# Weight-job bookkeeping for the last feed-forward round's down projection, over the seven-product accumulation into the residual tiles

A Trainium2 kernel in Tile, reviewed for correctness before it was run.

## The reference

~~~python
import math
import jax, jax.numpy as jnp
from jax import lax
import numpy as np
D_MODEL = 1024
BATCH = 1
SEQ = 512
DEPTH = 2
N_META = 16
MIX_WIDTH = D_MODEL
FOX_WIDTH = MIX_WIDTH // 2
RET_WIDTH = MIX_WIDTH - FOX_WIDTH
FOX_HEAD_DIM = 64
FOX_HEADS = FOX_WIDTH // FOX_HEAD_DIM
RET_HEADS = 4
RET_HEAD_DIM = RET_WIDTH // RET_HEADS
D_FF = -(-8 * D_MODEL // (3 * 256)) * 256
BLOCK_Q = 128
RET_CHUNK = 128
ROPE_BASE = 10000.0
EPS = 1e-6
FGATE_BIAS_MEAN = 3.0
RET_LOG_GAMMA = tuple(math.log(1.0 - 2.0 ** (-5 - h)) for h in range(RET_HEADS))
IN_SIZES = (FOX_WIDTH, FOX_WIDTH, FOX_WIDTH, FOX_HEADS, RET_WIDTH, RET_WIDTH, RET_WIDTH, RET_WIDTH)
IN_COLS = sum(IN_SIZES)
SPLIT_POINTS = tuple(int(v) for v in np.cumsum(IN_SIZES)[:-1])
kernel_name = "hymba_fox_retnet_hybrid"
def rmsnorm(x, g):
    x32 = x.astype(jnp.float32)
    y = x32 * lax.rsqrt(jnp.mean(x32 * x32, axis=-1, keepdims=True) + EPS)
    return (y * g.astype(jnp.float32)).astype(x.dtype)
def rotate(x, cos, sin):
    half = x.shape[-1] // 2
    x1, x2 = x[..., :half], x[..., half:]
    c = cos[None, :, None, :].astype(x.dtype)
    s = sin[None, :, None, :].astype(x.dtype)
    return jnp.concatenate([x1 * c - x2 * s, x1 * s + x2 * c], axis=-1)
def fox_attention(q, k, v, logf):
    B, L, H, Dh = q.shape
    scale = Dh ** -0.5
    c = jnp.cumsum(logf, axis=1).transpose(0, 2, 1)
    qh = q.transpose(0, 2, 1, 3)
    kh = k.transpose(0, 2, 1, 3)
    vh = v.transpose(0, 2, 1, 3)
    pos = jnp.arange(L)
    def attend(q_blk, c_q, q_pos, k_, v_, c_k, k_pos):
        s = jnp.einsum('bhqd,bhkd->bhqk', q_blk, k_).astype(jnp.float32) * scale
        s = s + c_q[..., :, None] - c_k[..., None, :]
        s = jnp.where(k_pos[None, :] <= q_pos[:, None], s, -jnp.inf)
        p = jax.nn.softmax(s, axis=-1)
        return jnp.einsum('bhqk,bhkd->bhqd', p.astype(v_.dtype), v_)
    meta_out = attend(qh[:, :, :N_META], c[:, :, :N_META], pos[:N_META],
                      kh[:, :, :N_META], vh[:, :, :N_META], c[:, :, :N_META], pos[:N_META])
    n_blk = (L - N_META) // BLOCK_Q
    q_real = qh[:, :, N_META:].reshape(B, H, n_blk, BLOCK_Q, Dh).transpose(2, 0, 1, 3, 4)
    c_real = c[:, :, N_META:].reshape(B, H, n_blk, BLOCK_Q).transpose(2, 0, 1, 3)
    pos_real = pos[N_META:].reshape(n_blk, BLOCK_Q)
    real_out = lax.map(lambda a: attend(a[0], a[1], a[2], kh, vh, c, pos),
                       (q_real, c_real, pos_real))
    real_out = real_out.transpose(1, 2, 0, 3, 4).reshape(B, H, L - N_META, Dh)
    out = jnp.concatenate([meta_out, real_out], axis=2)
    return out.transpose(0, 2, 1, 3)
def retention_chunkwise(q, k, v):
    B, L, H, Dh = q.shape
    log_g = jnp.array(RET_LOG_GAMMA, dtype=jnp.float32)
    def intra(qc, kc, vc, n):
        idx = jnp.arange(n)
        diff = idx[:, None] - idx[None, :]
        dec = jnp.where(diff >= 0,
                        jnp.exp(jnp.maximum(diff, 0)[None].astype(jnp.float32) * log_g[:, None, None]),
                        0.0)
        s = jnp.einsum('bnhd,bmhd->bhnm', qc, kc).astype(jnp.float32) * dec
        return jnp.einsum('bhnm,bmhd->bnhd', s, vc.astype(jnp.float32))
    qm, km, vm = q[:, :N_META], k[:, :N_META], v[:, :N_META]
    o_meta = intra(qm, km, vm, N_META)
    m_idx = jnp.arange(N_META, dtype=jnp.float32)
    k_dec_meta = jnp.exp((N_META - 1 - m_idx)[:, None] * log_g[None, :])
    state0 = jnp.einsum('bmhd,bmhe->bhde', km.astype(jnp.float32) * k_dec_meta[None, :, :, None],
                        vm.astype(jnp.float32))
    C = RET_CHUNK
    n_chunks = (L - N_META) // C
    j_idx = jnp.arange(C, dtype=jnp.float32)
    q_dec = jnp.exp((j_idx + 1.0)[:, None] * log_g[None, :])[None, :, :, None]
    k_dec = jnp.exp((C - 1.0 - j_idx)[:, None] * log_g[None, :])[None, :, :, None]
    chunk_dec = jnp.exp(C * log_g)[None, :, None, None]
    def to_chunks(t):
        return t[:, N_META:].reshape(B, n_chunks, C, H, Dh).transpose(1, 0, 2, 3, 4)
    def step(state, xs):
        qc, kc, vc = xs
        o = intra(qc, kc, vc, C) + jnp.einsum('bjhd,bhde->bjhe', qc.astype(jnp.float32) * q_dec, state)
        state = chunk_dec * state + jnp.einsum('bjhd,bjhe->bhde', kc.astype(jnp.float32) * k_dec,
                                               vc.astype(jnp.float32))
        return state, o
    _, o_real = lax.scan(step, state0, (to_chunks(q), to_chunks(k), to_chunks(v)))
    o_real = o_real.transpose(1, 0, 2, 3, 4).reshape(B, L - N_META, H, Dh)
    return jnp.concatenate([o_meta, o_real], axis=1)
def head_groupnorm(o, g):
    mu = jnp.mean(o, axis=-1, keepdims=True)
    var = jnp.mean(jnp.square(o - mu), axis=-1, keepdims=True)
    y = (o - mu) * lax.rsqrt(var + EPS)
    B, L, H, Dh = o.shape
    return y.reshape(B, L, H * Dh) * g.astype(jnp.float32)
def hybrid_layer(h, attn_norm_g, w_in, b_fgate, ret_gn_g, w_out,
                 ffn_norm_g, w_gate, w_up, w_down, cos, sin):
    B, L, _ = h.shape
    xn = rmsnorm(h, attn_norm_g)
    proj = jnp.einsum('bld,dc->blc', xn, w_in)
    fq, fk, fv, flog, rq, rk, rv, rg = jnp.split(proj, SPLIT_POINTS, axis=-1)
    logf = jax.nn.log_sigmoid(flog.astype(jnp.float32) + b_fgate.astype(jnp.float32))
    fshape = (B, L, FOX_HEADS, FOX_HEAD_DIM)
    fox_out = fox_attention(fq.reshape(fshape), fk.reshape(fshape), fv.reshape(fshape), logf)
    fox_out = fox_out.reshape(B, L, FOX_WIDTH)
    rshape = (B, L, RET_HEADS, RET_HEAD_DIM)
    rq_ = rotate(rq.reshape(rshape), cos, sin)
    rk_ = rotate(rk.reshape(rshape), cos, sin) * (RET_HEAD_DIM ** -0.5)
    ret = retention_chunkwise(rq_, rk_, rv.reshape(rshape))
    ret = head_groupnorm(ret, ret_gn_g).astype(h.dtype)
    ret_out = jax.nn.silu(rg) * ret
    mix = jnp.concatenate([fox_out, ret_out], axis=-1)
    h = h + jnp.einsum('blc,cd->bld', mix, w_out)
    hn = rmsnorm(h, ffn_norm_g)
    ff = jax.nn.silu(jnp.einsum('bld,df->blf', hn, w_gate)) * jnp.einsum('bld,df->blf', hn, w_up)
    return h + jnp.einsum('blf,fd->bld', ff, w_down)
def setup_inputs(seed: int = 0) -> dict:
    key = jax.random.key(seed)
    ks = jax.random.split(key, 12)
    f32 = jnp.float32
    x = jax.random.normal(ks[0], (BATCH, SEQ, D_MODEL), f32)
    meta_tokens = jax.random.normal(ks[1], (N_META, D_MODEL), f32)
    attn_norm = 1.0 + 0.02 * jax.random.normal(ks[2], (DEPTH, D_MODEL), f32)
    w_in = jax.random.normal(ks[3], (DEPTH, D_MODEL, IN_COLS), f32) * D_MODEL ** -0.5
    b_fgate = FGATE_BIAS_MEAN + 0.5 * jax.random.normal(ks[4], (DEPTH, FOX_HEADS), f32)
    ret_gn = 1.0 + 0.02 * jax.random.normal(ks[5], (DEPTH, RET_WIDTH), f32)
    w_out = jax.random.normal(ks[6], (DEPTH, MIX_WIDTH, D_MODEL), f32) * MIX_WIDTH ** -0.5
    ffn_norm = 1.0 + 0.02 * jax.random.normal(ks[7], (DEPTH, D_MODEL), f32)
    w_gate = jax.random.normal(ks[8], (DEPTH, D_MODEL, D_FF), f32) * D_MODEL ** -0.5
    w_up = jax.random.normal(ks[9], (DEPTH, D_MODEL, D_FF), f32) * D_MODEL ** -0.5
    w_down = jax.random.normal(ks[10], (DEPTH, D_FF, D_MODEL), f32) * D_FF ** -0.5
    final_norm = 1.0 + 0.02 * jax.random.normal(ks[11], (D_MODEL,), f32)
    return {"x": x, "meta_tokens": meta_tokens, "attn_norm": attn_norm, "w_in": w_in,
            "b_fgate": b_fgate, "ret_gn": ret_gn, "w_out": w_out, "ffn_norm": ffn_norm,
            "w_gate": w_gate, "w_up": w_up, "w_down": w_down, "final_norm": final_norm}
def reference(x, meta_tokens, attn_norm, w_in, b_fgate, ret_gn, w_out, ffn_norm,
              w_gate, w_up, w_down, final_norm):
    B = x.shape[0]
    meta = jnp.broadcast_to(meta_tokens[None].astype(x.dtype), (B, N_META, D_MODEL))
    h = jnp.concatenate([meta, x], axis=1)
    L = h.shape[1]
    inv_freq = ROPE_BASE ** (-jnp.arange(0, RET_HEAD_DIM, 2, dtype=jnp.float32) / RET_HEAD_DIM)
    ang = jnp.arange(L, dtype=jnp.float32)[:, None] * inv_freq[None, :]
    cos, sin = jnp.cos(ang), jnp.sin(ang)
    for i in range(DEPTH):
        h = hybrid_layer(h, attn_norm[i], w_in[i], b_fgate[i], ret_gn[i], w_out[i],
                         ffn_norm[i], w_gate[i], w_up[i], w_down[i], cos, sin)
    h = rmsnorm(h, final_norm)
    return h[:, N_META:]
_drawn_inputs = setup_inputs
def setup_inputs(seed=0):
    import zlib
    import numpy as np
    out = dict(_drawn_inputs(seed))
    spreads = {}
    factors = {'ret_gn': 4.224, 'ffn_norm': 2.727, 'final_norm': 2.824}
    for name, (base, spread) in spreads.items():
        noise = np.random.default_rng([zlib.crc32(name.encode()), seed]).standard_normal(out[name].shape)
        drawn = base * np.exp(spread * noise) if base else spread * noise
        out[name] = __import__('jax').numpy.asarray(drawn.astype(out[name].dtype))
    for name, factor in factors.items():
        out[name] = (out[name] * factor).astype(out[name].dtype)
    return out
~~~

## The kernel before

This version deadlocked:

~~~text
DeadlockException: Deadlock detected!
Tile whi0_17121 (needed by I-17123, InstTensorCopy from kernel.py::856) is waiting for a slot of tag 'whi0' (without tag= or offset=, a tile's tag is its name) of pool 'wp' (bufs=1); all of that tag's slots are held by whi0_17025.
Tile whi1_17139 (needed by I-17141, InstTensorCopy from kernel.py::856) is waiting for a slot of tag 'whi1' (without tag= or offset=, a tile's tag is its name) of pool 'wp' (bufs=1); all of that tag's slots are held by whi1_17056.
If the tiles on a line above must be live at the same time, raise bufs= for their tag or give some of them another tag.
  line 1502, in kernel: with tile.TileContext(nc) as tc:
~~~

Parts that the change does not touch are left out, as marked.

~~~python
import math
from contextlib import ExitStack
import numpy as np
import concourse.bass as bass
import concourse.tile as tile
from concourse import mybir
from concourse._compat import with_exitstack
F32 = mybir.dt.float32
F32R = mybir.dt.float32r
AF = mybir.ActivationFunctionType
ALU = mybir.AluOpType
D = 1024
NK = D // 128
SEQ = 512
META = 16
T = SEQ + META
DEPTH = 2
FH = 8
FP = FH // 2
RH = 4
DFF = 2816
NF = DFF // 128
ROUNDS = ((0, 2), (2, 6), (6, 10), (10, 14), (14, 18), (18, 22))
PLAIN = 2
SEVENTHS = (1, 2, 3, 4)
SEVEN = (0, 1, 2, 3)
HB = NK // 2
EPS = 1e-6
NBLK = SEQ // 128
TP = 128 * (NBLK + 1)
GAMMA = tuple(1.0 - 2.0 ** (-5 - h) for h in range(RH))
NEG = -1.0e30
HALF = T // 2
PSTEP = 416
UP = 0
LEAD = 14
@with_exitstack
def hybrid_kernel(ctx, tc, x_t, w_in, w_fl, w_out, w_gate, w_up, w_down, vecs, b_fg, rope, decay, mask, ident, out_t):
    nc = tc.nc
    const = ctx.enter_context(tc.tile_pool(name="const", bufs=1))
    state = ctx.enter_context(tc.tile_pool(name="state", bufs=1))
    wp = ctx.enter_context(tc.tile_pool(name="wp", bufs=2))
    tmp = ctx.enter_context(tc.tile_pool(name="tmp", bufs=2))
    h = [state.tile([128, T], F32, name=f"h{k}") for k in range(NK)]
    idt = const.tile([128, 128], F32, name="idt")
    msk = const.tile([128, T], F32, name="msk")
    pick = const.tile([32 + FH, FH], F32, name="pick")
    vec = const.tile([128, vecs.shape[1]], F32, name="vec")
    nc.scalar.dma_start(vec, vecs)
    bfg = const.tile([FH, DEPTH], F32, name="bfg")
    ones = const.tile([128, 128], F32R, name="ones")
    nc.vector.memset(ones.bitcast(F32), 1.0)
    wide = tmp.tile([128, T], F32R, name="wide", tag="sg", bufs=1)[:, 0:512]
    nc.vector.memset(wide.bitcast(F32), 1.0)
    epsc = const.tile([128, 1], F32, name="epsc")
    nc.vector.memset(epsc, EPS)
    onec = const.tile([128, 1], F32, name="onec")
# ... lines 58 to 62 left out
    def enter(name, side="left"):
# ... lines 64 to 67 left out
        if name:
            cm = tc.tile_pool(name=name, bufs=1, side=side, reuse_waits="tile")
            phase[side] = name, cm
            phase[name] = cm.__enter__()
    def enter_att(l):
        enter("att")
        enter("fox", "right")
        q_tiles[:] = [phase["fox"].tile([128, T], F32R, name=f"qo{s}") for s in range(2)]
        k_tiles[:] = [phase["fox"].tile([128, T], F32R, name=f"kc{s}") for s in range(2)]
        f_tiles[:] = [phase["fox"].tile([32 + FH, T], F32R, name="fs")]
# ... lines 78 to 82 left out
        p_tiles[:] = [phase["fox"].tile([128, PSTEP * NBLK + 128], F32, name="pr")]
        zero(l, ends(p_tiles[0])[96:128, :, META:2 * META])
        v_tiles[:] = [phase["fox"].tile([128, TP], F32, name=f"pd{i}") for i in range(2)]
        for t in v_tiles:
            zero(l, t[:, T:TP])
        t_tiles[:] = [phase["fox"].tile([128, NBLK + 1, T], F32R, name=f"pt{i}") for i in "hl"]
# ... lines 89 to 92 left out
        pm_tiles[:] = [phase["att"].tile([32, 32], F32, name=f"pm{i}") for i in range(2)] if l == 0 else []
        for t in pm_tiles:
            zero(l, t)
        end_tiles[:] = [phase["att"].tile([128, META], F32R, name=f"re{i}") for i in range(2)]
# ... lines 97 to 129 left out
    def fetch(j):
# ... lines 131 to 133 left out
        elif "raw" not in job:
            n = job["src"].shape[1]
            job["raw"] = wp.tile([128, NK, 128], F32, name="raw", tag="raw", bufs=4)
# ... lines 137 to 139 left out
    def slot(i):
        pool, n, size = (phase["ring"], f"f{i - 2}", HB) if i > 1 else (wp, f"{i}", NK)
        return [pool.tile([128, size, 128], F32R, name=p + n, tag=p + n, bufs=1) for p in ("whi", "wlo")]
# ... lines 143 to 226 left out
    def banks(ffn):
# ... lines 228 to 231 left out
        phase["banks"] = cms = [tc.tile_pool(name=n, bufs=k, space=bass.MemoryType.PSUM, reuse_waits="tile") for n, k in (("psd", 2), ("psa", 4))]
# ... lines 233 to 235 left out
    def bank_tile(key, n, i, shape):
# ... lines 237 to 242 left out
        return phase[key].tile([128, *shape], F32, name=tag, tag=tag, bufs=bufs)
# ... lines 244 to 250 left out
    def tt(name, dt=F32):
        tag, bufs = tags[name]
        return tmp.tile([128, T], dt, name=name, tag=tag, bufs=bufs)
    def at(tag, dt=F32R, shape=(128, T), bufs=None):
        return phase["att"].tile(list(shape), dt, name=tag, tag=tag, bufs=bufs)
    def fft(tag, dt=F32R, shape=(128, T), bufs=None):
        return phase["ffn"].tile(list(shape), dt, name=tag, tag=tag, bufs=bufs)
# ... lines 258 to 292 left out
    RSC = -1.0 / (2.0 * D)
    FULL = ((0, HALF), (HALF, T))
    REAL = ((META, T),)
# ... lines 296 to 299 left out
    def scale_split(st, gcol, cols, then=None):
        c = slice(cols[0][0], cols[-1][1])
        st["x"] = []
        for k in range(NK):
            xh = state.tile([128, T], F32R, name=f"xh{k}", tag=f"xh{k}")
            xl = state.tile([128, T], F32R, name=f"xl{k}", tag=f"xl{k}")
# ... lines 306 to 338 left out
    V_ATTN, V_FFN, V_FIN, V_GN = 0, 2 * NK, 4 * NK, 5 * NK
    ROWS = ((0, 64), (64, 128))
    def load_gates(l, st):
        st["wfr"] = wp.tile([128, NK, FH], F32, name="wfr", tag="wfr", bufs=1)
# ... lines 343 to 383 left out
    LOGS = "natural_log_exp_and_others"
    ROOTS = "abs_reciprocal_sqrt_and_small"
# ... lines 386 to 398 left out
    def fox_dense(l, g, ly, real, st):
        QC = REAL if real else FULL
# ... lines 401 to 450 left out
    def fox_steps(g, st, ly, real):
# ... lines 452 to 468 left out
        def scores(s, b):
# ... lines 470 to 475 left out
            for c0, c1 in segs:
# ... lines 477 to 480 left out
                nm = tmp.tile([128, 1], F32, name="nmax", tag="nmax", bufs=6)
# ... lines 482 to 488 left out
            if b < 0:
                rsum = tmp.tile([META, 1], F32, name="rsum", tag="rsum", bufs=4)
            else:
                if (s, b) == (0, 0):
                    st["sums"] = tmp.tile([128, NBLK, 2], F32, name="sums", tag="sums")
# ... lines 494 to 574 left out
    KOFF = (0, 128, 256, 384, SEQ)
    KLEN = (128, 128, 128, 128, META)
    def ret_dense(l, hd, ly, real, st, which, other):
        QC = REAL if real else FULL
# ... lines 579 to 617 left out
    def ret_steps(l, hd, st, real):
        QC = REAL if real else FULL
        qlo = META if real else 0
        kept = {}
        def values():
            vh = at("rvh", shape=(128, 5, 128))
            vl = at("rvl", shape=(128, 5, 128))
            mean = tmp.tile([128, 5, 1], F32, name="mean", tag="mean")
# ... lines 626 to 727 left out
        def head_norm():
            d = st["d"]
            r = col_rstd(st["parts"], 128, QC, "r", aside=hd == 2 and not real, mark=st)
            gn = tmp.tile([128, 1], F32, name="gn", tag="gn")
# ... lines 732 to 738 left out
        G = ((0,), (1,), (2, 3, 4))
# ... lines 740 to 760 left out
    def ffn(l, st, real, last):
        QC = REAL if real else FULL
        t0 = META if real else 0
        w = (T - t0) // 2
        HC = ((t0, t0 + w), (t0 + w, T))
# ... lines 766 to 890 left out
                forms[r, n, k] = hi, lo
            halves[k] = u2
            if r - 1 not in SEVENTHS:
                fourth_form(r, k)
        def odd(r):
            return r - 1 in SEVENTHS and not odd(r - 1)
        def fourth_form(r, k):
            if k == 0:
                forms[r] = [tt("sqh", F32R), tt("sql", F32R)]
            c, d = (halves[k][:, i] for i in range(2))
            hi, lo = forms[r, 4, k] = [two(t)[:, k] for t in forms[r]]
            nc.vector.tensor_sub(c, c, d)
            split(hi, lo, c)
        def form(r, n):
            return lambda k: forms[r, n, k]
        def act_block(f0, row, col):
            return lambda k: [two(t)[:, col] for t in acts[f0 + 2 * row + k]]
        class Pair:
            def __init__(self, r, p, other):
                self.r, self.p, self.other = r, p, other
                self.f0, self.f1 = ROUNDS[r]
                self.t = {}
                self.j = [add_job(load=self.load, make=m, n=n) for m, n in ((self.make1, 4), (self.make2, 4), (self.make3, 4), (self.make4, 2))]
            def load(self):
                if "r" not in self.t:
                    t = self.t["r"] = wp.tile([128, NK, 128], F32, name="raw", tag="raw", bufs=4)
                    for i in range(2):
                        nc.sync.dma_start(t[:, HB * i:HB * i + HB], w_down[l, 2 * self.p + i, :, self.f0:self.f1])
            def make1(self, hi, lo):
                splits(hi, lo, self.t["r"][:, 0:4])
            def make2(self, hi, lo):
                r = self.t["r"]
                s = self.t["s"] = fft("S", F32, (128, HB, 128), 2)
                nc.vector.tensor_add(s[:, 2:4], r[:, 4:6], r[:, 6:8])
                nc.vector.tensor_sub(s[:, 0:2], s[:, 2:4], r[:, 0:2])
                splits(hi, lo, s)
            def make3(self, hi, lo):
                r = self.t["r"]
                nc.vector.tensor_sub(r[:, 4:6], r[:, 0:2], r[:, 4:6])
                splits(hi, lo, r[:, 4:8])
            def make4(self, hi, lo):
                r, s = self.t["r"], self.t["s"]
                nc.vector.tensor_sub(r[:, 2:4], r[:, 2:4], s[:, 0:2])
                splits(hi, lo, r[:, 2:4])
            def home(self, n):
                if n in (1, 6, 5):
                    return shared()[:, self.p, (1, 6, 5).index(n)]
                i, col = {2: (0, 0), 3: (0, 1), 4: (1, 0), 7: (1, 1)}[n]
                return two(h[2 * self.p + i])[:, col]
            def bank(self, n):
                def go():
                    if n not in self.t:
                        if n in (6, 5):
                            ps = self.t["both"] = psum(self.other())
                            self.t[6], self.t[5] = ps[:, 0], ps[:, 1]
                        else:
                            self.t[n] = psum_a(spare(n in (2, 4)))
                    return self.t[n]
                return go
            def move(self, n, back):
                def go():
                    self.bank(n)()
                    if n in (6, 5):
                        o, v = shared()[:, self.p, 1:3], self.t["both"][:, :, 0:w]
                    else:
                        o, v = self.home(n), self.t[n][:, 0:w]
                    with tc.high_priority():
                        nc.scalar.copy(o, v) if back else nc.scalar.copy(v, o)
                return go
            def steps(self):
                b = lambda row, col: act_block(self.f0, row, col)
                first = self.r == SEVENTHS[0]
                x = {1: (0, 0, b(0, 0)), 2: (0, 2, b(1, 0)), 6: (1, 0, form(self.r, 2)), 5: (1, 2, form(self.r, 1)),
                     7: (2, 0, form(self.r, 3)), 4: (2, 2, form(self.r, 4)), 3: (3, 0, b(1, 1))}
                fresh = lambda n: first and n in (1, 6, 5)
                return ({n: product(self.j[j], o, t, self.bank(n), fresh(n), True, 2, None if n == 6 else self.move(n, True)) for n, (j, o, t) in x.items()},
                        {n: [] if fresh(n) else [self.move(n, False)] for n in x})
            def join(self):
                g = {n: self.home(n) for n in range(1, 8)}
                for o, x, y in ((2, 2, 1), (1, 1, 6), (5, 1, 5), (3, 3, 5), (1, 1, 7), (4, 4, 1), (7, 7, 5)):
                    nc.vector.tensor_add(g[o], g[x], g[y])
        def shared():
            if "shared" not in st:
                st["shared"] = fft("pp", F32, (128, NK // 2, 3, w))
            return st["shared"]
        def spare(i):
            return st["order"][2 + i]
        class Unit:
            def __init__(self, f):
                self.f = f
                self.t = {}
                self.w1 = [add_job(load=self.load, make=self.make1(i), n=HB) for i in range(2)]
            def second(self):
                self.w2 = add_job(load=self.load, make=self.make2, n=NK, unit=True)
            def third(self):
                self.w3 = [add_job(load=self.load, make=self.make3(i), n=HB) for i in range(2)]
            def last(self):
                self.w4 = add_job(load=self.load, make=self.make4, n=HB)
            def load(self):
                if "a" not in self.t:
                    for n, src, pool, tag, bufs in (("a", w_gate, wp, "raw", 4), ("b", w_up, phase["ffn"], "fraw", 2)):
                        self.t[n] = pool.tile([128, NK, 128], F32, name=tag, tag=tag, bufs=bufs)
                        nc.sync.dma_start(self.t[n], src[l, self.f])
            def make1(self, i):
                def go(hi, lo):
                    with tc.issue_after(st["ready"]) if self.f == PLAIN else ExitStack():
                        splits(hi, lo, self.t["a"][:, HB * i:HB * i + HB])
                return go
            def make2(self, hi, lo):
                a, b = self.t["a"], self.t["b"]
                s = self.t["s"] = fft("S", F32, (128, NK, 128), 2)
                with tc.high_priority() if self.f == PLAIN else ExitStack():
                    nc.vector.tensor_add(s[:, HB:NK], b[:, 0:HB], b[:, HB:NK])
                    nc.vector.tensor_sub(s[:, 0:HB], s[:, HB:NK], a[:, 0:HB])
                    splits(hi, lo, s)
            def make3(self, i):
                def go(hi, lo):
                    a, b = (self.t[n][:, HB * i:HB * i + HB] for n in "ab")
                    with tc.high_priority(60) if self.f == PLAIN else ExitStack():
                        if i == 0:
                            nc.vector.tensor_sub(b, a, b)
                        splits(hi, lo, b)
                return go
            def make4(self, hi, lo):
                a, s = self.t["a"], self.t["s"]
                nc.vector.tensor_sub(a[:, HB:NK], a[:, HB:NK], s[:, 0:HB])
                splits(hi, lo, a[:, HB:NK])
            def bank(self, n):
                def go():
                    if n not in self.t:
                        if "order" not in st:
                            st["order"], st["zy"] = [rot["psa"] + i for i in range(4)], rot["psd"]
                        if n == "x":
                            self.t["x"] = psum_a(st["order"][self.f % 2])
                        else:
                            ps = self.t["zy"] = psum(st["zy"] + self.f)
                            self.t["z"], self.t["y"] = ps[:, 0], ps[:, 1]
                    return self.t[n]
                return go
            def keep(self, i):
                def go():
                    z, y, x = (self.bank(n)()[:, 0:w] for n in "zyx")
                    with tc.high_priority():
                        if i == 0:
                            nc.scalar.copy(z, x)
                        elif i == 1:
                            self.t["e"] = fft("e", F32, (128, 272), 2)[:, 0:w]
                            nc.scalar.copy(self.t["e"], y)
                        elif i == 2:
                            nc.vector.tensor_add(y, x, self.t["e"])
                        else:
                            nc.vector.tensor_add(self.t["e"], x, self.t["e"])
                return go
            def gated(self):
                sg = self.t["sg"] = tt("sg")
                c = slice(t0, T)
                with tc.high_priority():
                    nc.vector.scalar_tensor_tensor(two(sg), self.t["zy"][:, :, 0:w], RSC, two(st["R"]), ALU.mult, ALU.mult)
                silu(sg[:, c], None if self.f < NF - 1 else ROOTS if last else LOGS)
                u = self.t["u"] = tt("tq")
                nc.vector.scalar_tensor_tensor(u[:, c], sg[:, c], RSC, st["R"][:, c], ALU.mult, ALU.mult)
            def done(self):
                u = self.t["u"]
                c = slice(t0, T)
                u2 = two(u)
                nc.vector.tensor_mul(u2[:, 0], self.t["x"][:, 0:w], u2[:, 0])
                nc.vector.tensor_mul(u2[:, 1], self.t["e"], u2[:, 1])
                fh, fl = act_tile(self.f)
                acts[self.f] = (fh, fl)
                if not seventh(self.f):
                    split(fh[:, c], fl[:, c], u[:, c])
                    return
                if self.f - ROUNDS[seventh(self.f)[0]][0] < 2:
                    split(two(fh)[:, 0], two(fl)[:, 0], u2[:, 0])
                else:
                    split(fh[:, c], fl[:, c], u[:, c])
                token_forms(self.f, u2)
            def head(self):
                x, z = (self.bank(n) for n in "xz")
                return (product(self.w1[0], 0, x_block(0, 0), x, True, False, done=self.keep(0)),
                        product(self.w1[1], 0, x_block(1, 0), z, False, True))
            def rows(self):
                x, y = (self.bank(n) for n in "xy")
                return (product(self.w2, HB, t_form(0), y, True, False, done=self.keep(1)),
                        product(self.w2, 0, t_form(2), x, False, False),
                        product(self.w3[0], 0, t_form(1), x, False, False, done=self.keep(3)),
                        product(self.w4, 0, x_block(1, 1), y, False, True, done=self.gated),
                        product(self.w3[1], 0, t_form(3), x, False, True, done=self.done))
        def down_jobs(p, f0, f1):
            n = f1 - f0
            t = {}
            def load():
                if t:
                    return
                t["r"] = wp.tile([128, NK, 128], F32, name="raw", tag="raw", bufs=4)
                for s in range(2):
                    nc.sync.dma_start(t["r"][:, s * n:s * n + n], w_down[l, 2 * p + s, :, f0:f1])
            def job(s, k):
                return add_job(load=load, make=lambda hi, lo: splits(hi, lo, t["r"][:, s * n:s * n + k * n]), n=k * n)
            if last and n == HB and p < 2:
                return [(job(0, 2), s * n) for s in range(2)]
            js = [job(0, 2)] if 2 * n <= HB else [job(s, 1) for s in range(2)]
            if last and n == HB and p == 3:
                t1 = []
                for s, j in enumerate(js):
                    jobs[j]["home"] = lambda s=s: room(t1, s)
            return [(j, 0) for j in js]
        def room(t, s):
            if not t:
                t.append(fft("tl1", shape=(128, 2, 4, w)).rearrange("p a b c -> p (a b c)")[:, 0:4 * HB * 128].rearrange("p (i a b) -> p i a b", i=4, a=HB))
            return t[0][:, 2 * s], t[0][:, 2 * s + 1]
        def quarter(j, p, f0, i, col):
            t = {}
            o = two(h[2 * p + i])[:, col]
            def bank():
                if not t:
                    t[0] = psum_a(spare(col))
                return t[0]
            def move(back):
                def go():
                    v = bank()[:, 0:w]
                    with tc.high_priority():
                        nc.scalar.copy(o, v) if back else nc.scalar.copy(v, o)
                return go
            return [move(False)], product(j, 2 * i, lambda k: [two(t)[:, col] for t in acts[f0 + k]], bank, False, True, 2, move(True))
        def apply(p):
            a, b = two(h[2 * p]), two(h[2 * p + 1])
            nc.vector.tensor_sub(a[:, 1], a[:, 1], b[:, 1])
            nc.vector.tensor_sub(b[:, 0], b[:, 0], b[:, 1])
        def down(j, m, f0, f1):
            n = f1 - f0
            ps = []
            def chunk(k):
                def go():
                    if k == 0:
                        ps.append(psum())
                    cols = QC if real else HC
                    _, hi, lo = jobs[j]["w"][0]
                    fh, fl = acts[f0 + k]
                    for i, (a, b) in enumerate(((hi, fh), (hi, fl), (lo, fh))):
                        for v, (c0, c1) in enumerate(cols):
                            nc.tensor.matmul(ps[0][:, v, 0:c1 - c0], a[:, k, :], b[:, c0:c1], start=(k == 0 and i == 0), stop=(k == n - 1 and i == 2))
                    if k == n - 1:
                        nc.vector.tensor_add(sv(h[m], real), pv(ps[0], real), sv(h[m], real))
                go.use = j, 2
                return go
            return [chunk(k) for k in range(n)]
        def own():
            return [(HB, *slot(i)) for i in (2, 3)]
        def apart():
            return [(HB, *[t[:, 0:HB * 128].rearrange("p (a b) -> p a b", a=HB) for t in act_tile(i)]) for i in (6, 7)]
        def follow(f):
            if f <= PLAIN or f + 1 == NF:
                return []
            units[f + 1] = Unit(f + 1)
            heads[f + 1] = units[f + 1].head()
            return heads[f + 1][0]
        steps = []
        fills = []
        for r, (f0, f1) in enumerate(ROUNDS):
            for f in range(f0, f1):
                if f < PLAIN:
                    if f == 0:
                        st["first"] = range(len(jobs), len(jobs) + 3)
                    steps += dense_steps(w_gate[l, f], [(0, xs, NK, QC, g_done(f) if f else held.append)], banks=f == 1, own=apart if f else own, far=f == 1, after=st["after"][2 * f])
                    steps += dense_steps(w_up[l, f], [(0, xs, NK, QC, u_done(f))], far=f == 0, after=st["after"][1 + 2 * f])
                    continue
                if f == PLAIN:
                    units = {i: Unit(i) for i in (f, f + 1)}
                    heads = {i: u.head() for i, u in units.items()}
                    steps += [s for i in range(2) for t in heads.values() for s in t[i]]
                u = units[f]
                z = [] if f < PLAIN + 2 else heads[f][1]
                p, g0, g1 = fills.pop(0)
                u.second()
                u.third()
                u.last()
                y, x2, x3, y2, x4 = u.rows()
                k2 = [u.keep(2)]
                if r - 1 in SEVENTHS:
                    pair = Pair(r - 1, p, lambda f=f: st["zy"] + f + 1)
                    d, b = pair.steps()
                    late = [[lambda r=r, k=k: fourth_form(r, k)] if r in SEVENTHS and f == f1 - 1 else [] for k in range(2)]
                    steps += b[1] + b[2] + y + b[6] + x2 + d[1] + d[2] + z + k2 + b[7] + d[6] + d[5] + d[7] + b[4] + x3 + y2 + b[3] + d[4] + late[0] + follow(f) + x4 + d[3] + late[1]
                    if r - 1 == SEVENTHS[-1]:
                        steps.append(pair.join)
                    continue
                j = down_jobs(p, g0, g1)[0][0]
                (b0, d0), (b1, d1), (b2, d2), (b3, d3) = (quarter(j, p, g0, i, c) for i in range(2) for c in range(2))
                if f == PLAIN:
                    steps += b0 + b1 + y + x2 + k2 + d0 + d1 + b2 + x3 + b3 + y2 + d2 + x4 + d3
                else:
                    steps += b0 + b1 + y + x2 + d0 + z + k2 + b2 + d1 + b3 + follow(f) + x3 + y2 + d2 + x4 + d3
                steps.append(lambda p=p: apply(p))
            fills = [(p, f0, f1) for p in range(NK // 2)]
        n = f1 - f0
        js = [j for p, _, _ in fills for j in down_jobs(p, f0, f1)]
        def turn_banks():
            rot["psa"], rot["psd"] = st["order"][3], st["zy"] + NF
        steps.append(turn_banks)
        def woven(groups, n0):
            g = groups[:n0]
            return [f for p in g for f in p[:-1]] + [p[-1] for p in g] + [f for p in groups[n0:] for f in p]
        if not last:
            steps += woven([down(js[m][0], m, f0, f1) for m in range(NK)], 2)
        else:
            PA, PB = (t0, t0 + 272), (t0 + 272, T)
            ca, cb = slice(*PA), slice(*PB)
            na, nb = PA[1] - PA[0], PB[1] - PB[0]
            fin = {}
            adds = []
            def add_part(m, c0, c1, bank):
                def go():
                    adds.append((m, bank()))
                    if c0 == t0 and m == 0:
                        return
                    for i, ps in adds:
                        f = nc.vector.tensor_add(h[i][:, c0:c1], ps[:, 0:c1 - c0], h[i][:, c0:c1])
                        if c0 > t0:
                            pin(f)
                    adds.clear()
                return go
            rnd = []
            for c0, c1 in (PA, PB):
                for m in range(NK):
                    ps = []
                    def bank(ps=ps, m=m, c0=c0):
                        if not ps:
                            if c0 == t0 and m < 2:
                                if "pair" not in fin:
                                    fin["pair"] = psum()
                                ps.append(fin["pair"][:, m])
                            else:
                                ps.append(psum_a())
                        return ps[0]
                    rnd.append(product(*js[m], lambda k, c0=c0, c1=c1: [t[:, c0:c1] for t in acts[f0 + k]],
                                   bank, True, True, n, add_part(m, c0, c1, bank)))
            rnd = woven(rnd, 5)
            def scale_a(m):
                nc.scalar.activation(fin["ya"][m // HB][:, m % HB], h[m][:, ca], AF.Copy, scale=gf[:, m:m + 1])
            def scale_b(*ms):
                for m in ms:
                    pin(nc.scalar.activation(fin["yb"][:, m], h[m][:, cb], AF.Copy, scale=gf[:, m:m + 1]))
            def square_b(m):
                if m == 0:
                    t, t2 = (fft("S", F32, (128, 4, w), 2) for _ in range(2))
                    fin["one"] = [t[:, i, 0:nb] for i in range(3)]
                    fin["acc"], fin["rb"], fin["tb"] = (t2[:, i, 0:nb] for i in range(3))
                    d = fin["acc"]
                elif m < NK - 3:
                    fin["sq", m] = d = tt("sq")[:, 0:nb]
                else:
                    d = fin["one"][m - NK + 3]
                pin(nc.scalar.activation(d, h[m][:, cb], AF.Square))
            def sum_b(m):
                pin(nc.vector.tensor_add(fin["acc"], fin["acc"], fin["sq", m]))
            def out(y, r, k, c0, c1):
                pair = r.unsqueeze(1).broadcast_to([128, 2, c1 - c0])
                pin(nc.vector.tensor_mul(y, y, pair))
                nc.sync.dma_start(out_t[k:k + 2, :, c0 - META:c1 - META].rearrange("k p c -> p k c"), y)
            def out_a(k):
                out(fin["ya"][k // HB][:, k % HB:k % HB + 2], fin["ra"], k, *PA)
            def out_b(k):
                out(fin["yb"][:, k:k + 2], fin["rb"], k, *PB)
            def root(r, v):
                pin(nc.scalar.activation(r, v, AF.Abs_reciprocal_sqrt, bias=epsc, scale=1.0 / D))
            def newton(i, r, v, a):
                if i == 0:
                    pin(nc.vector.tensor_mul(a, r, r))
                elif i == 1:
                    pin(nc.vector.scalar_tensor_tensor(a, v, D * EPS, a, ALU.add, ALU.mult))
                else:
                    pin(nc.vector.scalar_tensor_tensor(r, a, 3.0 * D, r, ALU.subtract, ALU.mult))
            def sums(v, parts):
                for i, t in enumerate(parts):
                    nc.tensor.matmul(v, ones if t.dtype == F32R else ones.bitcast(F32), t, start=(i == 0), stop=(i == len(parts) - 1))
            def after_a():
                fin["ya"] = [fft(f"th{i}", F32, (128, HB, na)) for i in range(2)]
                fin["yb"] = fft("tl0", F32, (128, NK, nb))
                acc = tt("ss")
                for m in range(NK):
                    sq = tt("sq") if m else acc
                    nc.scalar.activation(sq[:, ca], h[m][:, ca], AF.Square)
                    if m:
                        nc.vector.tensor_add(acc[:, ca], acc[:, ca], sq[:, ca])
                    scale_a(m)
                hi, lo = tt("sqh", F32R), tt("sql", F32R)
                nc.scalar.copy(hi[:, ca], acc[:, ca])
                fin["a"] = (hi[:, ca], lo[:, ca], acc[:, ca])
            def after_0():
                hi, lo, acc = fin["a"]
                pin(nc.vector.tensor_sub(lo, acc, hi.bitcast(F32)))
                square_b(0)
            def after_1():
                square_b(1)
            def after_2():
                fin["va"] = psum_a()[:, 0:na]
                sums(fin["va"], fin["a"][0:2])
                fin["ra"], fin["ta"] = (fft("e", F32, (128, 272), 2)[:, 0:na] for _ in range(2))
                root(fin["ra"], fin["va"])
                sum_b(1)
# ... lines 1292 to 1333 left out
    gf = const.tile([128, NK], F32, name="gf")
    nc.vector.tensor_scalar_mul(gf, vec[:, V_FIN:V_FIN + NK], RSC)
    def layer(l):
        real = l == DEPTH - 1
        QC = REAL if real else FULL
# ... lines 1339 to 1455 left out
def kernel(x, meta_tokens, attn_norm, w_in, b_fgate, ret_gn, w_out, ffn_norm, w_gate, w_up, w_down, final_norm):
# ... lines 1457 to 1496 left out
    for n, v in ins.items():
        v = np.ascontiguousarray(v)
        arrays[n] = v
        args.append(nc.dram_tensor(n, v.shape, mybir.dt.from_np(v.dtype), kind="ExternalInput").ap())
    args.append(nc.dram_tensor("out_t", (NK, 128, SEQ), F32, kind="ExternalOutput").ap())
# ... lines 1502 to 1507 left out
~~~

## The change

In the last layer's final feed-forward round, each pair of output blocks needs eight 128-wide weight blocks split into high and low parts, and these must stay resident for two token passes. For the first two pairs, the change creates one eight-block job and hands it out twice, at block offsets 0 and 4. Each of the two large weight slots then carries one whole pair, while the ring slots and a retired feed-forward tile carry the other two pairs. This is meant to remove the slot deadlock and save duplicate splitting work.

~~~diff
--- before.py
+++ after.py
@@ -1087,9 +1087,9 @@
                     nc.sync.dma_start(t["r"][:, s * n:s * n + n], w_down[l, 2 * p + s, :, f0:f1])
             def job(s, k):
                 return add_job(load=load, make=lambda hi, lo: splits(hi, lo, t["r"][:, s * n:s * n + k * n]), n=k * n)
             if last and n == HB and p < 2:
-                return [(job(0, 2), s * n) for s in range(2)]
+                return [(j, s * n) for j in [job(0, 2)] for s in range(2)]
             js = [job(0, 2)] if 2 * n <= HB else [job(s, 1) for s in range(2)]
             if last and n == HB and p == 3:
                 t1 = []
                 for s, j in enumerate(js):
~~~

## The check

The check is the build for the chip, then a run in the instruction-level simulator with its race detector on. The run must end, and the outputs must be finite and agree with the reference within bounds. The ways it can end:

A. it passes
B. a data race: two accesses to the same memory (SBUF, PSUM or DRAM) that nothing orders, a PSUM bank conflict among them
C. a semaphore race: a wait that different increments can meet, or an increment or clear that is not ordered with a wait and can change what the wait sees
D. deadlock or hang: instructions wait on each other for ever, whether the build finds the cycle, the simulator stops, or the run times out
E. NaN or inf turns up in an output or on the way
F. wrong values: finite, but they differ from the reference by more than the check allows
G. a read of memory that was never written or still holds another tile's data, or an access out of bounds
H. the build refuses the kernel: no space, an operand or instruction that the hardware rules do not allow, or a check of the builder such as low-precision accumulation
I. the chip stops the program with an error

## The review, before the run

**Slots (the earlier failure).** In the last round `n` is 4.
- The old line called `job(0, 2)` twice per pair, giving four eight-block jobs for `whi0` and `whi1`. All four are used in both the `PA` and `PB` passes, so they had to be live together in two slots.
- The new comprehension evaluates `[job(0, 2)]` once. Pairs 0 and 1 now need two large slots in total.
- Pair 2 makes two four-block jobs, which fit the ring slots. Pair 3 goes to `room`, where 4·4·128 = 2048 columns fit `tl1`'s 2·4·256.
- `js` still has eight entries.
- The planner's body is not shown, so its slot choice is inferred. The old report named only `whi0` and `whi1`.

**Offsets.** `load` puts block `s` at `s * n`, and the split covers `0:8`. `product(*js[m], …, n, …)` starts at 0 or 4. Safe. Sharing one job between products is already normal, since `quarter` uses one `j` four times.

**PSUM.** Tracing the pair banks, 1 and 2 are moved out before 7 and 4 take the same spare banks, and 3 follows 7. Products 6 and 5 share the other double-bank tile and are copied out before `follow(f)` refills it. Copy-then-accumulate uses banks that matmuls have already marked. The Trainium skill's PSUM page says ScalarE writes leave those bits alone, so this works.

**Unit algebra.** With S1 = a21+a22, S2 = S1−a11, S3 = a11−a21 and S4 = a12−S2, `y` becomes P1+P6+P5+P3. `x` ends as the first half of the up projection and `e` as the second. Correct.

**Residual in the seven-product down path.** This deserves the least trust. The homes are 2→h11, 3→h12, 4→h21, 7→h22. Products 1, 6 and 5 live in `shared()` and begin with `fresh(n)`, so they carry no residual.

Before these rounds, `apply` executes `nc.vector.tensor_sub(a[:, 1], a[:, 1], b[:, 1])` and `nc.vector.tensor_sub(b[:, 0], b[:, 0], b[:, 1])`. The homes then hold h11, h12−h22, h21−h22 and h22.

Tracing `join` with all products zero:
- `(2, 2, 1)` gives h11.
- `(1, 1, 6)` and `(5, 1, 5)` give 0.
- `(3, 3, 5)` gives h12−h22.
- `(1, 1, 7)` puts h22 into g1.
- `(4, 4, 1)` gives h21.
- `(7, 7, 5)` gives h22.

Three quadrants are restored. The quadrant at block 2p, second token half, stays short by h22. C12 = P1+P6+P5+P3 has no P7 in it, so nothing restores the term. Both subtractions would be right only if h22 rode in product 6. Here it rides in product 7, where only the subtraction on `b[:, 0]` is needed.

A repair in hidden code looks unlikely. The subtracted h22 already contains round 0's product from `quarter`. In the last layer the visible path runs `join`, then `add_part`, then squares of `h`. The error is as large as the residual stream and reaches four of the eight blocks over half the tokens, in both layers. It stays finite.

**Other checks.**
- `make3` and `make4` edit the loaded weight tiles in place in job order, and tracked dependencies order them.
- `fin["yb"]` needs 8·240 = 1920 columns of `tl0`, which fits.
- The final reductions divide by nothing that can reach zero, because `EPS` is added.
- Semaphores are all generated, and no manual wait appears.

Chances: A 17%, B 2%, C 1%, D 8%, E 1%, F 66%, G 2%, H 2%, I 1%.

Forecast: F.

## The result

The version gave wrong values.

~~~text
output 0 (1, 512, 1024): relative error 4.786e-01 (under 2e-2 is asked for); farthest at (0, 420, 854): 8.99299430847168 for -2.2986292839050293
~~~

## The repair

A later version passed the same check. Against the failing version:

~~~diff
--- before.py
+++ after.py
@@ -1108,20 +1108,19 @@
                 return t[0]
             def move(back):
                 def go():
                     v = bank()[:, 0:w]
                     with tc.high_priority():
                         nc.scalar.copy(o, v) if back else nc.scalar.copy(v, o)
                 return go
             return [move(False)], product(j, 2 * i, lambda k: [two(t)[:, col] for t in acts[f0 + k]], bank, False, True, 2, move(True))
         def apply(p):
-            a, b = two(h[2 * p]), two(h[2 * p + 1])
-            nc.vector.tensor_sub(a[:, 1], a[:, 1], b[:, 1])
+            b = two(h[2 * p + 1])
             nc.vector.tensor_sub(b[:, 0], b[:, 0], b[:, 1])
         def down(j, m, f0, f1):
             n = f1 - f0
             ps = []
             def chunk(k):
                 def go():
                     if k == 0:
                         ps.append(psum())
                     cols = QC if real else HC
~~~

## Why

The fault is in `apply`, which prepares the residual tiles before the seven-product rounds. It is not in the edited line.

**How the products are joined.** `join` runs `(2, 2, 1), (1, 1, 6), (5, 1, 5), (3, 3, 5), (1, 1, 7), (4, 4, 1), (7, 7, 5)`, each an in-place `tensor_add`. Expanded, the four results of a pair are:

- home 2: g2 + g1
- home 3: g3 + g1 + g6 + g5
- home 4: g4 + g1 + g6 + g7
- home 7: g7 + g1 + g6 + g5

**Where the residual sits.** `home` places 2 and 3 in the two token halves of `h[2 * p]`, and 4 and 7 in those of `h[2 * p + 1]`. Call their contents h11, h12, h21 and h22. Products 1, 6 and 5 live in `shared()` and start with `fresh(n)`, so they carry no residual. The others copy their home into PSUM first and accumulate on top.

So g7 brings h22 with it. It appears in two results: home 7, where it belongs, and home 4, where it does not. One correction is needed, h21 − h22, and `nc.vector.tensor_sub(b[:, 0], b[:, 0], b[:, 1])` makes it.

**The extra correction.** `nc.vector.tensor_sub(a[:, 1], a[:, 1], b[:, 1])` also turns h12 into h12 − h22. The sum at home 3 has no g7, so nothing adds h22 back. The second token half of each `h[2 * p]` leaves `join` short by h22.

`apply` runs once per pair in each layer, after each unit of round 1, where `r - 1` is 0 and so not in `SEVENTHS`. Both layers are therefore affected. The values stay finite, and every access is ordered and in bounds, so only the comparison objects.

The reported point fits. In the last layer `t0` is 16 and `w` is 256, so the second half is output tokens 256 to 511, and token 420 lies there. Feature 854 is 6·128 + 86, which is block 6, the first tile of pair 3, if the blocks are laid out in order.

**The edit under review.** The comprehension evaluates `[job(0, 2)]` once, so pairs 0 and 1 of the last layer's last round each make one eight-block job instead of two. The run now reaches an output, so the deadlock is gone. The `apply` lines were already in the deadlocked version, whose values could not be seen because its build stopped. The edit exposed the fault and did not cause it.

**The repair.** It deletes the subtraction on `a[:, 1]`. The new `b = two(h[2 * p + 1])` only drops the unused name. This hunk is the whole difference from the failing version and the check then passes, so it is a cure. The comprehension stays as it was.

**Not settled.** The evidence does not give each layer's share of the 4.786e-01, nor how that relative error is formed.

## On a chip

Yes: the subtraction is an ordinary Vector instruction on SBUF tiles, and a chip would carry it out and return the same kind of finite wrong values without an error. This rests on the code's arithmetic alone; no run on a chip is shown.

## The review in hindsight

The review was right in both cause and letter. The deciding step was to run `join` with every product set to zero, so that only the residual was left, and to compare each quadrant with what it should hold. That gave "The quadrant at block 2p, second token half, stays short by h22", with the reason "C12 = P1+P6+P5+P3 has no P7 in it". It also named the surviving subtraction correctly: "only the subtraction on `b[:, 0]` is needed". The repair deletes exactly the other one.

It did not stop once the edited line proved sound. It answered the slot question with counts, noting that the planner's slot choice was inferred, and then checked code whose values the deadlocked version could not show.

One small flaw: "reaches four of the eight blocks over half the tokens, in both layers" describes only the direct damage. The first layer's wrong quadrant feeds the second layer's norms and projections, so the error also reaches the other blocks. This does not alter the forecast.

## What to carry to other kernels

When a version that deadlocked at build is made to build, check the arithmetic of the whole region, because the deadlocked version could not show its values. For a Strassen- or Winograd-style product that accumulates onto a residual, set all products to zero and trace the residual through the pre-subtractions and the final join; every quadrant must come back unchanged. For each pre-subtraction, check that the accumulator carrying that residual enters that quadrant's sum, or that the term is added back in some other way.
